# A change to a kernel

A Trainium2 kernel in Tile. Each change is traced through the code before it is run; then its result is given, and at the end why.

## The inputs

From the reference program:

~~~python
D_MODEL = 1024
BATCH = 1
SEQ = 1024
DEPTH = 1
CHUNK = 64
Q_BLOCK = 128
NORM_EPS = 1e-6
MLA_HEADS = 8
MLA_Q_RANK = 384
MLA_KV_RANK = 256
MLA_NOPE = 64
MLA_ROPE = 32
MLA_QK_DIM = MLA_NOPE + MLA_ROPE
MLA_V = 64
ROPE_THETA = 10000.0
FOX_HEADS = 8
FOX_HEAD_DIM = 64
FOX_WIDTH = FOX_HEADS * FOX_HEAD_DIM
SSM_HEADS = 16
SSM_HEAD_DIM = 64
SSM_INNER = SSM_HEADS * SSM_HEAD_DIM
SSM_GROUPS = 2
SSM_STATE = 128
SSM_CONV = 4
SSM_XBC = SSM_INNER + 2 * SSM_GROUPS * SSM_STATE
D_FF = 2816
FFN_CONV = 3
N_BRANCH = 3
MLA_OUT = MLA_HEADS * MLA_V
MLA_IN = MLA_Q_RANK + MLA_KV_RANK + MLA_ROPE
FOX_IN = 3 * FOX_WIDTH + FOX_HEADS
SSM_IN = SSM_INNER + SSM_XBC + SSM_HEADS
GATE_IN = N_BRANCH * D_MODEL
D_IN = MLA_IN + FOX_IN + SSM_IN + GATE_IN
kernel_name = "hybrid_mla_fox_ssd_gated_block"
~~~

The reference program's inputs, by name, type and shape:

~~~text
x: float32 [1, 1024, 1024]
positions: int32 [1, 1024]
norm_mix_g: float32 [1, 1024]
w_in: float32 [1, 1024, 7864]
b_gate: float32 [1, 3072]
mla_q_norm_g: float32 [1, 384]
mla_w_uq: float32 [1, 384, 768]
mla_kv_norm_g: float32 [1, 256]
mla_w_ukv: float32 [1, 256, 1024]
mla_q_gain: float32 [1, 96]
mla_k_gain: float32 [1, 96]
fox_q_gain: float32 [1, 64]
fox_k_gain: float32 [1, 64]
fox_b_f: float32 [1, 8]
ssm_conv_w: float32 [1, 4, 1536]
ssm_conv_b: float32 [1, 1536]
ssm_dt_bias: float32 [1, 16]
ssm_A_log: float32 [1, 16]
ssm_D: float32 [1, 16]
ssm_norm_g: float32 [1, 1024]
w_br_mla: float32 [1, 512, 1024]
w_br_fox: float32 [1, 512, 1024]
w_br_ssm: float32 [1, 1024, 1024]
w_out: float32 [1, 1024, 1024]
norm_ffn_g: float32 [1, 1024]
ffn_w_up: float32 [1, 1024, 5632]
ffn_conv_w: float32 [1, 3, 5632]
ffn_conv_b: float32 [1, 5632]
ffn_w_down: float32 [1, 2816, 1024]
~~~

## The kernel

This version passes the check below. Parts that the changes do not touch are left out, as marked.

~~~python
import math
from contextlib import ExitStack
import numpy as np
import concourse.bass as bass
import concourse.tile as tile
from concourse import mybir
from concourse.masks import make_identity
from concourse._compat import with_exitstack
F32 = mybir.dt.float32
F32R = mybir.dt.float32r
BF16 = mybir.dt.bfloat16
I32 = mybir.dt.int32
AF = mybir.ActivationFunctionType
ALU = mybir.AluOpType
AX = mybir.AxisListType.X
PSUM = bass.MemoryType.PSUM
DRAM = bass.MemoryType.DRAM
P = 128
D = 1024
S = 1024
NT = S // P
NK = D // P
EPS = 1e-6
MAGIC = 12582912.0
RSQRT_MAGIC = 0x5F3759DF
NEG = -1.0e30
C_Q, C_KV, C_FQ, C_F, C_Z, C_XBC, C_DT, C_G = 0, 384, 672, 2208, 2216, 3240, 4776, 4792
FF = 2816
NFF = FF // P
NFH = NFF // 2
def f32(ap):
    return ap.bitcast(F32)
@with_exitstack
def block_kernel(ctx: ExitStack, tc: tile.TileContext, x, positions, norm_mix_g, w_in, b_gate,
# ... lines 35 to 39 left out
    V, A, G, T, SY = nc.vector, nc.scalar, nc.gpsimd, nc.tensor, nc.sync
    def TP(name, bufs, **kw):
        if kw.get("space") != DRAM:
            kw["reuse_waits"] = "tile"
        return tc.tile_pool(name=name, bufs=bufs, **kw)
    cp = ctx.enter_context(TP("const", 1))
    phn = ctx.enter_context(ExitStack())
    hp = phn.enter_context(TP("hn", 1))
# ... lines 48 to 51 left out
    def const(shape, dt, name):
        return (cp if name in keep else cp2).tile(shape, dt, name=name, tag=name)
    def scratch(shape, name, dt=F32):
        return dp.tile(shape, dt, name=name, tag=name)
# ... lines 56 to 69 left out
    cp.tile([P, 8], F32, name="lead", tag="lead")
    rp0 = ctx.enter_context(TP("lead_r", 1, side="right"))
    rp0.tile([P, 24], F32, name="leadr", tag="leadr")
    ident = const([P, P], F32, "ident")
    make_identity(nc, ident)
    cp2.tile([P, 8], F32, name="lead2", tag="lead2")
    identb = const([P, P], BF16, "identb")
    G.tensor_copy(identb, ident)
    ones = const([P, P], F32, "ones")
    G.memset(ones, 1.0)
    tri = const([P, P], F32, "tri")
    G.affine_select(out=tri, in_=ones, compare_op=ALU.is_ge, fill=0.0, base=0,
                    pattern=[[1, P]], channel_multiplier=-1)
    strict = const([P, P], F32, "strict")
    G.affine_select(out=strict, in_=ones, compare_op=ALU.is_gt, fill=0.0, base=0,
                    pattern=[[-1, P]], channel_multiplier=1)
    mssd = const([P, 4, P], BF16, "mssd")
    G.memset(mssd, 0.0)
    G.affine_select(out=mssd, in_=mssd, compare_op=ALU.is_ge, fill=NEG, base=0,
                    pattern=[[0, 4], [1, P]], channel_multiplier=-1)
    mfox = const([P, P], BF16, "mfox")
    G.memset(mfox, 0.0)
    G.affine_select(out=mfox, in_=mfox, compare_op=ALU.is_ge, fill=NEG, base=0,
                    pattern=[[-1, P]], channel_multiplier=1)
    mmla = const([P, P], BF16, "mmla")
    G.memset(mmla, 0.0)
    G.memset(mmla[0:64, 64:128], NEG)
    def bcast(src, n, name, pool=None):
        t = (pool or cp2).tile([P, n], F32, name=name, tag=name, bufs=1)
        SY.dma_start(t, src.partition_broadcast(P))
        return t
    pc_g = const([P, 84], F32, "pc_g")
    pc_f1 = const([P, 88], F32, "pc_f1")
    pc_f2 = const([P, 88], F32, "pc_f2")
    pc_n = const([P, NK], F32, "pc_n")
    gq_col = const([96, 1], F32, "gq_col")
    gk_col = const([96, 1], F32, "gk_col")
    fq_col = const([P, 1], F32, "fq_col")
    fk_col = const([P, 1], F32, "fk_col")
    cnt = [0]
    def uid(s):
        cnt[0] += 1
        return f"{s}_{cnt[0]}"
    def split(h, l, src, he=None, le=None):
        he = he or A
        le = le or V
        i = A.activation(h, src, AF.Copy) if he is A else he.tensor_copy(h, src)
        return i, le.tensor_sub(l, src, f32(h))
    def rsqrt(pool, y, v, n):
        yi = pool.tile([P, n], I32, name=uid("rs_i"), tag="rs_i")
        V.tensor_single_scalar(yi, v.bitcast(I32), 1, op=ALU.logical_shift_right)
        V.tensor_scalar(y.bitcast(I32), yi, -1, RSQRT_MAGIC, op0=ALU.mult, op1=ALU.add)
        vh = pool.tile([P, n], F32, name=uid("rs_v"), tag="rs_v")
        V.tensor_scalar_mul(vh, v, -0.5)
        for _ in range(3):
            t = pool.tile([P, n], F32, name=uid("rs_t"), tag="rs_t")
# ... lines 126 to 131 left out
    def mm3(ps, lh, ll, rh, rl, nk):
        n = 3 * nk
        i = 0
        for k in range(nk):
            for a, b in ((lh, rh), (lh, rl), (ll, rh)):
                T.matmul(ps, a(k), b(k), start=(i == 0), stop=(i == n - 1))
                i += 1
    def alloc_hn():
        h = [hp.tile([P, NK, 512], F32R, name=uid("hnh"), tag=f"hnh{i}") for i in range(2)]
        l = [hp.tile([P, NK, 512], F32R, name=uid("hnl"), tag=f"hnl{i}") for i in range(2)]
        return h, l
    def norm_tile(pool, tag, spool, psp, xt, gbc, h, l, t, ptag):
        wide = t > 1
        if wide:
            xg = pool.tile([P, D], F32, name=uid("xg"), tag="xg", bufs=1)
            G.tensor_mul(xg, xt, gbc)
        xn = pool.tile([P, D], F32, name=uid("xn"), tag=tag)
        ss = spool.tile([P, 1], F32, name=uid("nss"), tag="nss")
        A.activation(xn, xt, AF.Square, accum_out=ss)
        v = spool.tile([P, 1], F32, name=uid("nv"), tag="nv")
        V.tensor_scalar(v, ss, 1.0 / D, EPS, op0=ALU.mult, op1=ALU.add)
        r = spool.tile([P, 1], F32, name=uid("nr"), tag="nr")
        rsqrt(spool, r, v, 1)
        if wide:
            A.activation(xn, xg, AF.Copy, scale=r)
        else:
            V.scalar_tensor_tensor(out=xn, in0=xt, scalar=r, in1=gbc, op0=ALU.mult, op1=ALU.mult)
        half, c0 = t // 4, (t % 4) * P
        for g in range(2):
            pt = psp.tile([P, 4, P], F32, name=uid("pt"), tag=ptag, bufs=2)
# ... lines 162 to 169 left out
    def tok(hl, t):
        half, c0 = t // 4, (t % 4) * P
        return lambda k: hl[half][:, k, c0:c0 + P]
    w_inv = w_in[0].rearrange("(k p) c -> p k c", p=P)
    small = const([P, NT, 24], F32, "small")
    pjp = ExitStack()
    psp = pjp.enter_context(TP("psb", 1, space=PSUM))
    def acc(name="acc", tag="mm"):
        return psp.tile([P, 512], F32, name=uid(name), tag=tag, bufs=4 if tag == "mm" else 2)
    def tps(shape=None):
        return psp.tile(shape or [P, 4, P], F32, name=uid("tp"), tag="tp", bufs=2)
    def rotary(rp):
        def rt():
            return rp.tile([P, NT, 16], F32, name=uid("rt"), tag="rt", bufs=8)
        def rts(a, m, b):
            o = rt()
            G.tensor_scalar(o, a, float(m), float(b), op0=ALU.mult, op1=ALU.add)
            return o
        def radd(a, b):
            o = rt()
            G.tensor_add(o, a, b)
            return o
        def rround(a, m):
            return rts(rts(a, m, MAGIC), 1.0, -MAGIC)
        pos_i = rp.tile([P, NT], I32, name="pos_i", tag="pos_i", bufs=1)
        SY.dma_start(pos_i, positions.rearrange("o (t p) -> p (o t)", p=P))
        pos_f = rp.tile([P, NT], F32, name="pos_f", tag="pos_f", bufs=1)
        tc.keep_in_program_order(G.tensor_copy(pos_f, pos_i))
        invt = rp.tile([P, 16], F32, name="invt", tag="invt", bufs=1)
# ... lines 199 to 201 left out
        ang = rt()
        G.tensor_mul(ang, pos_f.unsqueeze(2).to_broadcast([P, NT, 16]),
                     invt.unsqueeze(1).to_broadcast([P, NT, 16]))
        TWO_PI = 2.0 * math.pi
        def parts(c):
            p1 = round(c * 2.0 ** 8) / 2.0 ** 8
            p2 = round((c - p1) * 2.0 ** 19) / 2.0 ** 19
            return p1, p2, c - p1 - p2
        CP = parts(TWO_PI)
        def reduced(n, c):
            k = rround(n, c / TWO_PI)
            r = None
            for pc, p2 in zip(parts(c), CP):
                d = radd(rts(n, pc, 0.0), rts(k, -p2, 0.0))
                r = d if r is None else radd(r, d)
            return r
# ... lines 218 to 231 left out
        rc = rt()
        V.tensor_scalar(rc, r, lim, -lim, op0=ALU.min, op1=ALU.max)
        ra = rt()
        V.scalar_tensor_tensor(out=ra, in0=rc, scalar=-1.0, in1=rc, op0=ALU.mult, op1=ALU.max)
        hpi = rp.tile([P, 1], F32, name="hpi", tag="hpi", bufs=1)
        G.memset(hpi, math.pi / 2)
        A.activation(sin, rc, AF.Sin)
        A.activation(cos, ra, AF.Sin, bias=hpi, scale=-1.0)
    def columns(rp):
        pr = rp.tile([84, P], F32, name="pr_g", tag="pr", bufs=1)
# ... lines 242 to 244 left out
        pt = psp.tile([P, 84], F32, name="pcp", tag="tp", bufs=2)
        T.transpose(pt, pr, ident[0:84, 0:84])
        A.activation(pc_g, pt, AF.Copy, scale=0.5)
        for dst, srcs in ((pc_f1, (ffn_conv_w[:, 0, :], ffn_conv_w[:, 1, :])),
                          (pc_f2, (ffn_conv_w[:, 2, :], ffn_conv_b))):
            pr = rp.tile([88, P], F32, name=uid("pr_f"), tag="pr", bufs=1)
            for i, s in enumerate(srcs):
                SY.dma_start(pr[44 * i:44 * i + 44, :], s.rearrange("o (r p) -> (o r) p", p=P))
            pt = psp.tile([P, 88], F32, name=uid("pcp"), tag="tp", bufs=2)
            T.transpose(pt, pr, ident[0:88, 0:88])
            A.activation(dst, pt, AF.Copy)
        pr = rp.tile([NK, P], F32, name="pr_n", tag="prn", bufs=1)
        SY.dma_start(pr, ssm_norm_g.rearrange("o (r p) -> (o r) p", p=P))
        pt = psp.tile([P, NK], F32, name="pcn", tag="tp", bufs=2)
# ... lines 259 to 272 left out
    cos = chp.tile([P, NT, 16], F32, name="cos", tag="cos")
    sin = chp.tile([P, NT, 16], F32, name="sin", tag="sin")
    ssk = chp.tile([P, P], F32, name="ssk", tag="ssk")[:, 0:NT]
    krs = chp.tile([P, NT, 32], F32, name="krs", tag="krs")
    def four(n):
        return chp.tile([P, 4, 5, P], F32R, name=uid(n), tag=n)
# ... lines 279 to 282 left out
    with ExitStack() as p0:
# ... lines 284 to 288 left out
        def wsplit(pool, tag, shape, pieces):
            h = pool.tile(shape, F32R, name=tag + "h", tag=tag + "h", bufs=1)
            l = pool.tile(shape, F32R, name=tag + "l", tag=tag + "l", bufs=1)
            for k, c0, c1, srcs in pieces:
                raw = mp.tile([P, 1, 512], F32, name=uid("raw"), tag="raw", bufs=3)[:, 0, :]
                for a, b, src in srcs:
                    SY.dma_start(raw[:, a:b], src)
                split(h[:, k, c0:c1], l[:, k, c0:c1], raw[:, 0:c1 - c0])
            return h, l
        def load_x(t):
            xt = ap_.tile([P, D], F32, name=uid("xt"), tag="xt", bufs=3)
            SY.dma_start(xt, x[0, t * P:(t + 1) * P, :])
            xts.append(xt)
        w1h, w1l = (mp.tile([P, NK, 384], F32R, name=n, tag=n, bufs=1) for n in ("w1h", "w1l"))
        w2h, w2l = (mp.tile([P, NK, 312], F32R, name=n, tag=n, bufs=1) for n in ("w2h", "w2l"))
        def load_cols(k0, k1, c0=0, c1=672):
            if k1 <= 6:
                raw = wraw[k0 // 3][:, k0 % 3:k0 % 3 + k1 - k0, :]
            elif k1 == 7:
                raw = mp.tile([P, 1, 672], F32, name=uid("raw"), tag="sq", bufs=1)
            else:
                raw = mp.tile([P, 1, 512], F32, name=uid("raw"), tag="raw", bufs=3)[:, :, 0:c1 - c0]
            SY.dma_start(raw, w_inv[:, k0:k1, C_Q + c0:C_Q + c1])
            return k0, k1, c0, c1, raw
        def split_cols(k0, k1, c0, c1, raw):
            if c0 == 0:
                split(w1h[:, k0:k1, :], w1l[:, k0:k1, :], raw[:, :, 0:384])
            if c1 == 672:
                split(w2h[:, k0:k1, 0:288], w2l[:, k0:k1, 0:288], raw[:, :, 384 - c0:672 - c0])
# ... lines 318 to 322 left out
        rfd = mp.tile([P, NK, 24], F32, name="rfd", tag="rfd", bufs=1)
# ... lines 324 to 333 left out
        for t in range(NT):
# ... lines 335 to 347 left out
            sq = mp.tile([P, 672], F32, name=uid("sq"), tag="sq", bufs=1)
            ss = mp.tile([P, 2], F32, name=uid("ss"), tag="ss")
# ... lines 350 to 354 left out
            v = mp.tile([P, 2], F32, name=uid("v2"), tag="v2")
            V.tensor_scalar(v[:, 0:1], ss[:, 0:1], 1.0 / 384, EPS, op0=ALU.mult, op1=ALU.add)
            V.tensor_scalar(v[:, 1:2], ss[:, 1:2], 1.0 / 256, EPS, op0=ALU.mult, op1=ALU.add)
            r = mp.tile([P, 2], F32, name=uid("r2"), tag="r2")
            rsqrt(mp, r, v, 2)
            cn = mp.tile([P, 640], F32, name=uid("cn"), tag="cn", bufs=1)
# ... lines 361 to 379 left out
    def f32r_halves(w):
        return w.rearrange("p a b c -> p (a b c)")[:, 0:NK * 256].rearrange("p (k c) -> p k c", c=256)
    def load_v(h, l, c0):
        for k in range(0, NK, 2):
            raw = fvp.tile([P, 2, 256], F32, name=uid("raw"), tag="vr", bufs=2)
            SY.dma_start(raw, w_inv[:, k:k + 2, C_FQ + 1024 + c0:C_FQ + 1280 + c0])
            split(h[:, k:k + 2, :], l[:, k:k + 2, :], raw)
        return h, l
    def values(t, c0, vt):
        vh, vl = vcols[c0 // 256]
        p = acc("fxv", "mv")[:, 0:256]
        mm3(p, tok(hnh, t), tok(hnl, t), lambda k: vh[:, k, :], lambda k: vl[:, k, :], NK)
        split(vt[:, :, 0:64], vt[:, :, 64:128], p.rearrange("p (h d) -> p h d", d=64))
        SY.dma_start(fv_d[t * P:(t + 1) * P, c0 // 64:c0 // 64 + 4, :], f32(vt))
    raws = []
    def load512(c0):
        for k in range(0, NK, 2):
            if c0 == C_Z:
                raw = zrp.tile([P, 2, 512], F32, name=uid("raw"), tag="zr", bufs=4)
            else:
                raw = f32(fpl.tile([P, 2, 512], F32R, name=uid("raw"), tag=("wh", "wl")[k // 2 % 2]))
            SY.dma_start(raw, w_inv[:, k:k + 2, c0:c0 + 512])
            raws.append((k, raw))
    def heads_turn(t, qn, kn):
        for src, col, dsts in ((qn, gq_col, (q_h, q_l)), (kn, gk_col, (k_h, k_l))):
            for g in range(2):
# ... lines 406 to 408 left out
                sh = mp.tile([96, 4, P], F32R, name=uid("sh"), tag="sh")
                sl = mp.tile([96, 4, P], F32R, name=uid("sl"), tag="sl")
# ... lines 411 to 415 left out
    with ExitStack() as pm:
# ... lines 417 to 421 left out
        def rope(eng, dst, src, t, n):
            c = cos[:, t:t + 1, :].to_broadcast([P, n, 16])
            s = sin[:, t:t + 1, :].to_broadcast([P, n, 16])
            a, b = src[:, :, 0:16], src[:, :, 16:32]
            for op, o, u, w in ((eng.tensor_sub, dst[:, :, 0:16], c, s), (eng.tensor_add, dst[:, :, 16:32], s, c)):
                t1, t2 = (mp.tile([P, n, 16], F32, name=uid("rp"), tag=f"rp{i}_{n}", bufs=1) for i in (1, 2))
                eng.tensor_mul(t1, a, u)
                eng.tensor_mul(t2, b, w)
                op(o, t1, t2)
        vcols = [load_v(*(fvp.tile([P, NK, 256], F32R, name=n, tag=n) for n in ("vh", "vl")), 0)]
        for t in range(NT):
            if t == 5:
                vcols.append(load_v(*(f32r_halves(four(n)) for n in ("chA", "clA")), 256))
            qn = mp.tile([P, 8, 96], F32, name=uid("qn"), tag="qn")
            kv = mp.tile([P, 8, 64], F32, name=uid("kv"), tag="kv")
            vv = mp.tile([P, 8, P], F32R, name=uid("vv"), tag="vv", bufs=1)
# ... lines 438 to 453 left out
            sq = mp.tile([P, 8, 96], F32, name=uid("sq"), tag="sq", bufs=1)
            A.activation(sq, qn, AF.Square)
            ssq = mp.tile([P, 16], F32, name=uid("ssq"), tag="ssq")
            V.reduce_sum(ssq[:, 0:8], sq, axis=AX)
            kn = mp.tile([P, 8, 96], F32, name=uid("kn"), tag="kn")
# ... lines 459 to 461 left out
            vq = mp.tile([P, 16], F32, name=uid("vq"), tag="vq")
            V.tensor_scalar(vq, ssq, 1.0 / 96, EPS, op0=ALU.mult, op1=ALU.add)
            rq = mp.tile([P, 16], F32, name=uid("rq"), tag="rq")
# ... lines 465 to 467 left out
            qr = mp.tile([P, 8, 32], F32, name=uid("qr"), tag="qr", bufs=1)
            G.tensor_mul(qr, qn[:, :, 64:96], grq.unsqueeze(1).to_broadcast([P, 8, 32]))
            rope(G, qn[:, :, 64:96], qr, t, 8)
            krg = mp.tile([P, 1, 32], F32, name=uid("krg"), tag="krg", bufs=1)
            G.tensor_mul(krg, krs[:, t:t + 1, :], grk.unsqueeze(1))
            krr = mp.tile([P, 1, 32], F32, name=uid("krr"), tag="krr", bufs=1)
# ... lines 474 to 477 left out
        for i in range(NT + 3):
            values(i % NT, i // NT * 256, fvp.tile([P, 4, P], F32R, name=uid("fv"), tag="fv", bufs=2))
# ... lines 480 to 482 left out
        for t in range(3, NT):
            values(t, 256, zrp.tile([P, 4, P], F32R, name=uid("fv"), tag="fv", bufs=4))
# ... lines 485 to 487 left out
    def set512(n):
        return [xp.tile([P, NK, 512], F32R, name=uid(i), tag=f"{i}{n % 2}", bufs=1) for i in ("w5h", "w5l")]
    w5 = [set512(n) for n in (1, 0)][::-1]
    sets = [0]
    def split512():
        k, raw = raws.pop(0)
        if k == 0:
            sets[0] += 1
            if sets[0] > 2:
                w5.append(set512(sets[0] - 1))
        h, l = w5[sets[0] - 1]
        split(h[:, k:k + 2, :], l[:, k:k + 2, :], raw)
# ... lines 500 to 510 left out
    b24 = fp.tile([P, 24], F32, name="b24", tag="b24")
    SY.dma_start(b24[:, 0:8], fox_b_f[0].partition_broadcast(P))
    SY.dma_start(b24[:, 8:24], ssm_dt_bias[0].partition_broadcast(P))
    def ft(n, shape=(P, NT, 24), d=F32):
        return fp.tile(list(shape), d, name=n, tag=n)
# ... lines 516 to 518 left out
    def gate_sums():
        V.tensor_add(yv, small, b24.unsqueeze(1).to_broadcast([P, NT, 24]))
        V.scalar_tensor_tensor(out=yn, in0=yv, scalar=-1.0, in1=yv, op0=ALU.mult, op1=ALU.min)
# ... lines 522 to 531 left out
        V.scalar_tensor_tensor(out=q_, in0=q_, scalar=1.0, in1=s_, op0=ALU.add, op1=ALU.mult)
        V.tensor_scalar_max(mn[:, :, 8:24], yv[:, :, 8:24], 0.0)
        V.scalar_tensor_tensor(out=dt, in0=q_[:, :, 8:24], scalar=2.0, in1=mn[:, :, 8:24],
                               op0=ALU.mult, op1=ALU.add)
        V.tensor_scalar_min(mn[:, :, 0:8], yv[:, :, 0:8], 0.0)
        V.scalar_tensor_tensor(out=lf, in0=q_[:, :, 0:8], scalar=-2.0, in1=mn[:, :, 0:8],
                               op0=ALU.mult, op1=ALU.add)
# ... lines 539 to 543 left out
        V.scalar_tensor_tensor(out=dtA, in0=dt, scalar=-1.0,
                               in1=Ab.unsqueeze(1).to_broadcast([P, NT, 16]), op0=ALU.mult, op1=ALU.mult)
        dv = dtA.rearrange("p t h -> p (t h)")
        yield
        F = ft("F", (P, NT, 8))
# ... lines 549 to 555 left out
        Fh, Fl = (fpl.tile([8, S], F32R, name=n, tag="t4", bufs=4) for n in ("Fh", "Fl"))
# ... lines 557 to 565 left out
        neg = fp.tile([8, P], F32, name="neg", tag="neg")
# ... lines 567 to 588 left out
        ct = fp.tile([P, 2, P], F32R, name="ct", tag="ct")
        split(ct[:, 0, :], ct[:, 1, :], pt)
        SY.dma_start(cum_d.rearrange("a r s -> r a s"), f32(ct))
    with px:
        def down_sums(k):
            w1, w2, s12, s34 = (fpl.tile([P, 2, 512], F32, name=uid("ws"), tag="t4", bufs=4) for _ in range(4))
            for w, r in ((w1, k), (w2, k + NFH)):
                tc.keep_in_program_order(SY.dma_start(
                    w, ffn_w_down[0, r * P:r * P + P, :].rearrange("p (b c) -> p b c", b=2)))
            G.tensor_sub(s12[:, 0, :], w1[:, 1, :], w1[:, 0, :])
            G.tensor_sub(s34[:, 0, :], w2[:, 1, :], w1[:, 1, :])
            G.tensor_sub(s12[:, 1, :], w2[:, 1, :], s12[:, 0, :])
            G.tensor_sub(s34[:, 1, :], w2[:, 0, :], s12[:, 1, :])
            SY.dma_start(wsum_d[k, :, 0:2, :], s12)
            SY.dma_start(wsum_d[k, :, 2:4, :], s34)
# ... lines 604 to 606 left out
        def turned(which, t, qn):
# ... lines 608 to 611 left out
            sh = xp.tile([P, 4, P], F32R, name=uid("fsh"), tag="fsh", bufs=2)
            sl = xp.tile([P, 4, P], F32R, name=uid("fsl"), tag="fsl", bufs=2)
# ... lines 614 to 620 left out
        with tc.manual_schedule(engines={mybir.EngineType.PE, mybir.EngineType.DVE, mybir.EngineType.Activation}):
            for i, which in enumerate((3, 0, 1, 4)):
                wh, wl = w5[i]
                for t in range(NT):
# ... lines 625 to 637 left out
                    if which > 2:
                        th = xp.tile([P, 512], F32, name=uid("th"), tag="fsq")
                        A.activation(th, p, AF.Tanh, scale=0.5)
                        zt = xp.tile([P, 512], F32, name=uid("zt"), tag="fqn")
# ... lines 642 to 644 left out
                    else:
                        sq = xp.tile([P, 512], F32, name=uid("fsq"), tag="fsq")
                        A.activation(sq, p, AF.Square)
                        ss = xp.tile([P, 8], F32, name=uid("fss"), tag="fss")
                        V.reduce_sum(ss, sq.rearrange("p (h d) -> p h d", d=64), axis=AX)
                        v = xp.tile([P, 8], F32, name=uid("fv8"), tag="fv8")
                        V.tensor_scalar(v, ss, 1.0 / 64, EPS, op0=ALU.mult, op1=ALU.add)
                        r = xp.tile([P, 8], F32, name=uid("fr8"), tag="fr8")
                        rsqrt(xp, r, v, 8)
                        qn = xp.tile([P, 8, 64], F32, name=uid("fqn"), tag="fqn")
                        V.tensor_mul(qn, p.rearrange("p (h d) -> p h d", d=64),
                                     r.unsqueeze(2).to_broadcast([P, 8, 64]))
                        waiting.append((units, which, t, qn))
    pf.close()
    pjp.close()
    def load_w(pool, src, nk=NK, he=None, le=None):
        raw = pool.tile([P, nk, P], F32, name=uid("wr"), tag="wr")
        SY.dma_start(raw, src)
        h = pool.tile([P, nk, P], F32R, name=uid("wh"), tag="wh")
        l = pool.tile([P, nk, P], F32R, name=uid("wl"), tag="wl")
        split(h, l, raw, he, le)
        return h, l
# ... lines 667 to 670 left out
    def later(us, fn):
        h = [clk[0] + us, uid(""), fn]
        queue.append(h)
        return h
    def run_until(us):
        while queue:
            h = min(queue, key=lambda e: e[0])
            if h[0] > us:
                return
            queue.remove(h)
            h[2]()
    def force(h):
        if h is not None and any(e is h for e in queue):
            run_until(h[0])
    class Ring:
        def __init__(self, pool, shape, dt, tag, bufs):
            self.a = (pool, shape, dt, tag, bufs)
            self.last = []
        def get(self):
            pool, shape, dt, tag, bufs = self.a
            if len(self.last) >= bufs:
                force(self.last[-bufs][0])
            self.last.append([None])
            return pool.tile(shape, dt, name=uid(tag), tag=tag, bufs=bufs), self.last[-1]
# ... lines 695 to 697 left out
    def fill_load(c0):
        raw, rl = f_wr.get()
        SY.dma_start(raw, w_inv[:, :, c0:c0 + P])
        h, _ = f_wh.get()
        l, _ = f_wl.get()
        later(4.0, lambda: A.activation(h, raw, AF.Copy))
        rl[0] = later(5.3, lambda: V.tensor_sub(l, raw, f32(h)))
        return h, l, rl
# ... lines 706 to 708 left out
        def step(us, fn):
            h = later(t[0], fn)
            t[0] += us
            return h
        def tap(d, c0, c1):
            w = pc_g[:, 24 + 12 * (3 - d) + j:25 + 12 * (3 - d) + j]
            return lambda: V.scalar_tensor_tensor(out=a[:, c0:c1], in0=u[:, c0 - d:c1 - d], scalar=w,
                                                  in1=a[:, c0:c1], op0=ALU.mult, op1=ALU.add)
        def out(c0, c1):
            return lambda: V.scalar_tensor_tensor(out=u[:, c0:c1], in0=u[:, c0:c1], scalar=1.0, in1=a[:, c0:c1],
                                                  op0=ALU.add, op1=ALU.mult)
# ... lines 720 to 763 left out
    fill = all_fill()
    owed = [0.0]
    def advance(gen):
        c = next(gen, None)
        if c is not None:
            clk[0] += c
            run_until(clk[0])
        return c
    def merge(streams, fill_us):
        st = [[e[0], max(e[1], 0.01), 0.0, e[2] if len(e) > 2 else 0.0] for e in streams]
# ... lines 774 to 789 left out
    def load_head(pool, br, h):
        o = Head()
        o.br, o.h = br, h
        t = [pool.tile([P, S], F32R, name=uid(n), tag=n) for n in ("qk0", "qk1", "qk2", "qk3")]
# ... lines 794 to 804 left out
    def load_values(pool, o):
        o.vv = pool.tile([P, NT, P], F32R, name=uid("vv"), tag="vv")
        SY.dma_start(f32(o.vv), (v_d, fv_d)[o.br].rearrange("(t p) h c -> p t h c", p=P)[:, :, o.h, :])
    def row_chunks(i):
        n = i + 1
        if n <= 4:
            return [(0, n * P)]
        c = (n + 1) // 2 if n < 8 else 4
        return [(0, c * P), (c * P, n * P)]
# ... lines 814 to 844 left out
        def norm():
            if two:
                V.tensor_add(rs[:, 2:3], rs[:, 0:1], rs[:, 1:2])
            V.reciprocal(rs[:, 3:4], rs[:, 2:3] if two else rs[:, 0:1])
            G.tensor_scalar(p_[:, 0:n * P], p_[:, 0:n * P], rs[:, 3:4], 0.0, op0=ALU.mult, op1=ALU.add)
# ... lines 850 to 852 left out
    def scores(o, jp, pn):
        for i in (2 * jp, 2 * jp + 1):
            yield from score_row(o, i, pn)
    def values(o, jp, pn):
        po = o_acc[:, jp % 2, :]
        def pv(kp, th, tl):
            full = kp < jp
            k0, k1 = 2 * kp, 2 * kp + 1
            T.matmul(po, o.vv[:, k0, :], th[:, 0:256], start=kp == 0, stop=False)
            if full:
                T.matmul(po, o.vv[:, k1, :], th[:, 256:512], start=False, stop=False)
                T.matmul(po, o.vv[:, k1, :], tl[:, 256:512], start=False, stop=False)
            else:
                T.matmul(po[0:64, 128:256], o.vv[:, k1, 0:64], th[:, 256:384], start=False, stop=False)
                T.matmul(po[0:64, 128:256], o.vv[:, k1, 64:128], th[:, 256:384], start=False, stop=False)
                T.matmul(po[0:64, 128:256], o.vv[:, k1, 0:64], tl[:, 256:384], start=False, stop=False)
            T.matmul(po, o.vv[:, k0, :], tl[:, 0:256], start=False, stop=not full)
        def done():
            o1, l1 = a_o1.get()
            o2, l2 = a_o2.get()
            later(0.3, lambda: A.activation(o1, po[64:128, :], AF.Copy))
            o_last[jp % 2] = later(0.31, lambda: A.activation(o2, po[0:64, :], AF.Copy))
            def fin():
                V.tensor_add(o2, o2, o1)
                SY.dma_start(att_d[o.br][o.h * 64:o.h * 64 + 64, jp * 256:jp * 256 + 256], o2)
            l1[0] = l2[0] = later(2.2, fin)
        for _, rl in pn:
            force(rl[0])
        for kp in range(jp + 1):
# ... lines 882 to 891 left out
            pl[0] = later(c + 0.6, lambda th=th, tl=tl, pt=pt, off=off: V.tensor_sub(
                tl[:, :off], pt[:, :off], f32(th[:, :off])))
            pend.append((pv, kp, th, tl, pl, jp, done if kp == jp else None))
            yield c
            if len(pend) > PVLAG:
                run_pv()
                yield 0.44
    PVLAG = 2
    pend = []
    o_last = [None, None]
    def run_pv():
        pv, kp, th, tl, pl, jp, done = pend.pop(0)
        force(pl[0])
        if kp == 0:
            force(o_last[jp % 2])
        pv(kp, th, tl)
        if done is not None:
            done()
    def cost_s(jp, n=3):
        return sum(n * max(b - a, 256) / 2400 for i in (2 * jp, 2 * jp + 1) for a, b in row_chunks(i)) + 0.1
    def cost_v(jp):
        return 0.88 * jp + 0.33 + 0.39
    FILL_ATT = 1.0
    FILL_SSD = [11.0] * 8 + [11.0, 15.0]
    with ExitStack() as pt__:
        atp = pt__.enter_context(TP("atp", 2))
        psp = pt__.enter_context(TP("psa", 1, space=PSUM))
        atp_lead = atp.tile([P, 64], F32, name="lead4", tag="lead4", bufs=1)
# ... lines 920 to 926 left out
        o_acc = psp.tile([P, 2, 256], F32, name="o", tag="o")
        with tc.manual_schedule(engines={mybir.EngineType.PE, mybir.EngineType.DVE}):
# ... lines 929 to 934 left out
            for n in range(len(units) + 2):
                st, share = [], 0.0
                if n < len(units):
                    hn_, jp = units[n]
# ... lines 939 to 942 left out
                    pn = []
                    done.append((heads[hn_], jp, pn))
                    share += cost_s(jp)
                    st.append((scores(heads[hn_], jp, pn), cost_s(jp, len(heads[hn_].passes))))
                if n >= 2:
                    share += cost_v(done[n - 2][1])
                    st.append((values(*done[n - 2]), cost_v(done[n - 2][1])))
                merge(st, FILL_ATT * share)
            while pend:
                run_pv()
# ... lines 953 to 955 left out
    with ExitStack() as ps__:
# ... lines 957 to 962 left out
        for r in (0, 4):
            G.affine_select(out=ind, in_=ind, compare_op=ALU.not_equal, fill=-1.0, base=-r,
                            pattern=[[-1, 4], [0, P]], channel_multiplier=1)
        seg_r = [pool.tile([P, 4, P], F32R, name=f"segr{q}", tag=f"segr{q}", bufs=1) for q in range(4)]
        seg_l = [pool.tile([P, 4, P], F32R, name=f"segl{q}", tag=f"segl{q}", bufs=1) for q in range(2)]
        for t in seg_r:
            V.tensor_copy(t, ind)
        for t in seg_l:
            V.tensor_copy(t, ones.unsqueeze(1).to_broadcast([P, 4, P]))
        def seg_cols(c, q):
            SY.dma_start(f32(seg_r[q][8:10, :, :]), cum_d[:, 16 * c + 4 * q:16 * c + 4 * q + 4, :])
        def seg_rows(c):
            for a in range(2):
                SY.dma_start(f32(seg_l[c % 2][4 * a:4 * a + 4, :, :]),
                             cum_d[a, 16 * c:16 * c + 16, :].rearrange("(q h) s -> h q s", h=4))
        def load_bc(o, c):
            o.bc = pool.tile([P, 4, P], F32, name=uid("bc"), tag="bc", bufs=3)
            SY.dma_start(o.bc, xbc_d[8:12, :, c * P:c * P + P].rearrange("j p s -> p j s"))
        def load_xs(o, c):
            o.xs, _ = f_t4.get()
            o.xs = o.xs.rearrange("p (j s) -> p j s", j=8)
            SY.dma_start(o.xs, xbc_d[0:8, :, c * P:c * P + P].rearrange("j p s -> p j s"))
        def hb(t, c, hs=slice(0, 16)):
            return t[:, c, hs].unsqueeze(2).to_broadcast([P, hs.stop - hs.start, 64])
        def ssd_a(o, c):
            if c + 1 < NT:
                seg_rows(c + 1)
                load_bc(obj[c + 1], c + 1)
            xT = pool.tile([P, D], F32, name=uid("xT"), tag="xT", bufs=1)
            for g in range(2):
                pt = psp.tile([P, 512], F32, name=uid("stp"), tag="ts", bufs=2)
                for j in range(4):
                    T.transpose(pt[:, j * P:j * P + P], o.xs[:, 4 * g + j, :], ident)
                A.activation(xT[:, 512 * g:512 * g + 512], pt, AF.Copy)
                yield 0.44
            if c + 1 < NT:
                load_xs(obj[c + 1], c + 1)
            xv = xT.rearrange("p (h d) -> p h d", d=64)
            o.xdt = pool.tile([P, 16, 64], F32, name=uid("xdt"), tag="xdt")
            V.tensor_mul(o.xdt, xv, hb(dt, c))
            o.xdd = pool.tile([P, 16, 64], F32, name=uid("xdd"), tag="xdd", bufs=1)
            V.tensor_mul(o.xdd, xv, hb(dend, c))
            o.y = pool.tile([P, 16, 64], F32, name=uid("y"), tag="y", bufs=3)
            V.tensor_mul(o.y, xv, Db.unsqueeze(2).to_broadcast([P, 16, 64]))
            o.E = []
            o.bT = pool.tile([P, 2, P], F32, name=uid("bT"), tag="bT")
            for g in range(2):
                hs = slice(8 * g, 8 * g + 8)
                pcb = psp.tile([P, 512], F32, name=uid("pcb"), tag="seg", bufs=2)
                T.matmul(pcb[:, 0:P], o.bc[:, g, :], o.bc[:, 2 + g, :], start=True, stop=True)
                cbm = pool.tile([P, P], F32, name=uid("cbm"), tag="cbm")
                T.transpose(pcb[:, P:2 * P], o.bc[:, g, :], ident)
                V.tensor_mul(cbm, pcb[:, 0:P], tri)
                A.activation(o.bT[:, g, :], pcb[:, P:2 * P], AF.Copy)
                yield 0.33
                for q in range(2):
                    pse = psp.tile([P, 512], F32, name=uid("pse"), tag="seg", bufs=2)
                    T.matmul(pse, seg_l[c % 2][:, 2 * g + q, :], seg_r[2 * g + q].rearrange("r h i -> r (h i)"),
                             start=True, stop=False)
                    T.matmul(pse, identb, mssd.rearrange("p h i -> p (h i)"), start=False, stop=True)
                    if c + 1 < NT:
                        seg_cols(c + 1, 2 * g + q)
                    E = pool.tile([P, 4, P], F32, name=uid("E"), tag="E", bufs=8)
                    A.activation(E, pse.rearrange("p (h i) -> p h i", h=4), AF.Exp)
                    V.tensor_mul(E, E, cbm.unsqueeze(1).to_broadcast([P, 4, P]))
                    o.E.append(E)
                    yield 0.43
        def ssd_b(o, c, prev):
            zt, _ = f_t4.get()
            SY.dma_start(zt, z_d[c * P:c * P + P, :])
            for g in range(2):
                hs = slice(8 * g, 8 * g + 8)
                py = psp.tile([P, 8, 64], F32, name=uid("py"), tag="py", bufs=2)
                for q in range(2):
                    for hh in range(4):
                        T.matmul(py[:, 4 * q + hh, :], o.E[2 * g + q][:, hh, :],
                                 o.xdt[:, 8 * g + 4 * q + hh, :], start=True, stop=True)
                    if q == 0:
                        yield 0.88
                V.tensor_add(o.y[:, hs, :], o.y[:, hs, :], py)
                yield 0.88
                if prev is not None:
                    po = psp.tile([P, 512], F32, name=uid("pof"), tag="ts", bufs=2)
                    T.matmul(po, o.bc[:, 2 + g, :], prev.hst[:, hs, :], start=True, stop=True)
                    tmp = pool.tile([P, 8, 64], F32, name=uid("yo"), tag="yo", bufs=1)
                    V.tensor_mul(tmp, po.rearrange("p (h d) -> p h d", d=64), hb(ea, c, hs))
                    V.tensor_add(o.y[:, hs, :], o.y[:, hs, :], tmp)
                    yield 0.86
            if c + 1 < NT:
                o.hst = pool.tile([P, 16, 64], F32, name=uid("hst"), tag="hst")
                for g in range(2):
                    hs = slice(8 * g, 8 * g + 8)
                    ps_ = psp.tile([P, 512], F32, name=uid("pst"), tag="ts", bufs=2)
                    T.matmul(ps_, o.bT[:, g, :], o.xdd[:, hs, :], start=True, stop=True)
                    psv = ps_.rearrange("p (h d) -> p h d", d=64)
                    if prev is None:
                        V.tensor_copy(o.hst[:, hs, :], psv)
                    else:
                        V.tensor_mul(o.hst[:, hs, :], prev.hst[:, hs, :], hb(cdec, c, hs))
                        V.tensor_add(o.hst[:, hs, :], o.hst[:, hs, :], psv)
                    yield 0.86
            yf = o.y.rearrange("p h d -> p (h d)")
            V.scalar_tensor_tensor(out=yf, in0=yf, scalar=0.5, in1=zt, op0=ALU.mult, op1=ALU.mult)
            o.yT = pool.tile([P, 8, P], F32, name=uid("yT"), tag="yT", bufs=1)
            ss = pool.tile([P, 1], F32, name=uid("yss"), tag="yss")
            A.activation(o.yT.rearrange("p j s -> p (j s)"), yf, AF.Square, accum_out=ss)
            v = pool.tile([P, 1], F32, name=uid("yv1"), tag="yv1")
            V.tensor_scalar(v, ss, 1.0 / D, EPS, op0=ALU.mult, op1=ALU.add)
            r = pool.tile([P, 1], F32, name=uid("yr1"), tag="yr1")
            rsqrt(pool, r, v, 1)
            A.activation(yf, yf, AF.Copy, scale=r)
        def ssd_c(o, c):
            yf = o.y.rearrange("p h d -> p (h d)")
            for g in range(2):
                pt = psp.tile([P, 512], F32, name=uid("stp"), tag="ts", bufs=2)
                for j in range(4):
                    T.transpose(pt[:, j * P:j * P + P], yf[:, (4 * g + j) * P:(4 * g + j + 1) * P], ident)
                A.activation(o.yT[:, 4 * g:4 * g + 4, :], pt.rearrange("p (j s) -> p j s", j=4), AF.Copy)
                yield 0.44
            SY.dma_start(ys_d[:, :, c * P:c * P + P].rearrange("j p s -> p j s"), o.yT)
        with tc.manual_schedule(engines={mybir.EngineType.PE}):
            obj = {c: Head() for c in range(NT)}
            load_bc(obj[0], 0)
            seg_rows(0)
            for q in range(4):
                seg_cols(0, q)
            load_xs(obj[0], 0)
            merge([], 10.0)
            for c in range(NT + 2):
                st = []
                if c < NT:
                    st.append((ssd_a(obj[c], c), 3.26))
                if 0 <= c - 2 < NT:
                    st.append((ssd_c(obj[c - 2], c - 2), 0.88, 0.6 if c <= NT else 0.9))
                if 0 <= c - 1 < NT:
                    st.append((ssd_b(obj[c - 1], c - 1, obj.get(c - 2)), 6.6, 0.25 if c < NT else 0.1))
                merge(st, FILL_SSD[c])
            for _ in range(4):
                if advance(fill) is None:
                    break
    mix.close()
    with ExitStack() as pe_:
        mgs = [pe_.enter_context(TP(f"mg{i}", 1)) for i in range(4)]
        mp_ = pe_.enter_context(TP("mgp", 1))
        psp = pe_.enter_context(TP("pse", 6, space=PSUM))
        merged = [mgs[j // 2].tile([P, S], F32, name=f"mg{j}", tag=f"mg{j}") for j in range(NK)]
        while advance(fill) is not None:
            pass
        run_until(clk[0] + 100.0)
        mh, ml = alloc_hn()
        for b, wsrc, nk in ((1, w_br_fox, 4), (0, w_br_mla, 4), (2, w_br_ssm, 8)):
            ah, al = [], []
            for k in range(nk):
                raw = fpl.tile([P, S], F32, name=uid("ar"), tag="t4", bufs=4)
                SY.dma_start(raw, ys_d[k] if b == 2 else att_d[b][k * P:k * P + P, :])
                h = mp_.tile([P, S], F32R, name=uid("ah"), tag="ah", bufs=8)
                l = mp_.tile([P, S], F32R, name=uid("al"), tag="al", bufs=8)
                if b == 2:
                    A.activation(h, raw, AF.Copy, scale=pc_n[:, k:k + 1])
                    V.scalar_tensor_tensor(out=l, in0=raw, scalar=pc_n[:, k:k + 1], in1=f32(h),
                                           op0=ALU.mult, op1=ALU.subtract)
                else:
                    split(h, l, raw)
                ah.append(h)
                al.append(l)
            wv = wsrc[0].rearrange("(k p) c -> p k c", p=P)
            for j in range(NK):
                wh, wl = load_w(fpl, wv[:, :, j * P:j * P + P], nk)
                g = fpl.tile([P, S], F32, name=uid("gl"), tag="t4", bufs=4)
                SY.dma_start(g, g_d[b][j])
                for half in range(2):
                    hs = slice(512 * half, 512 * half + 512)
                    ps = psp.tile([P, 512], F32, name=uid("ybr"), tag="half")
# ... lines 1136 to 1142 left out
                    if b == 2:
                        V.tensor_add(m, m, g[:, hs])
                        i0 = A.activation(mh[half][:, j, :], m, AF.Copy, scale=0.5)
                        i1 = V.scalar_tensor_tensor(out=ml[half][:, j, :], in0=m, scalar=0.5,
                                                    in1=f32(mh[half][:, j, :]), op0=ALU.mult, op1=ALU.subtract)
# ... lines 1148 to 1152 left out
    def whl():
        turn[0] += 1
        pool, bufs = (fp3, 1) if turn[0] % 3 == 0 else (fpl, 2)
        return (pool.tile([P, NK, P], F32R, name=uid(n), tag=n, bufs=bufs) for n in ("wh", "wl"))
    pt3 = ExitStack()
    t3p = pt3.enter_context(TP("t3p", 1, side="right"))
    T3f = t3p.tile([P, 4, 512], F32, name="T3f", tag="T3f")
    psp = ctx.enter_context(TP("psf", 1, space=PSUM))
    h2h, h2l = mh, ml
    def norm2(t, xt):
        xn = fpl.tile([P, D], F32, name=uid("xn"), tag="t4", bufs=4)
        ss = t3p.tile([P, 1], F32, name=uid("nss"), tag="nss", bufs=2)
        A.activation(xn, xt, AF.Square, accum_out=ss)
        v = t3p.tile([P, 1], F32, name=uid("nv"), tag="nv", bufs=2)
        V.tensor_scalar(v, ss, 1.0 / D, EPS, op0=ALU.mult, op1=ALU.add)
        r = t3p.tile([P, 1], F32, name=uid("nr"), tag="nr", bufs=2)
        rsqrt(t3p, r, v, 1)
        V.scalar_tensor_tensor(out=xn, in0=xt, scalar=r, in1=gff, op0=ALU.mult, op1=ALU.mult)
# ... lines 1171 to 1173 left out
        for g in range(2):
            pt = psp.tile([P, 4, P], F32, name=uid("pt"), tag="mm", bufs=2)
            for j in range(4):
                k = 4 * g + j
                T.transpose(pt[:, j, :], xn[:, k * P:(k + 1) * P], ident)
            pts.append(pt)
            if half == 0 or g == 1:
                hs = h2h[half][:, 4 * g:4 * g + 4, cs]
                A.activation(hs, pt, AF.Copy)
                V.tensor_sub(h2l[half][:, 4 * g:4 * g + 4, cs], pt, f32(hs))
        if half == 1:
            b12 = xrp.tile([P, 4, P], F32, name=uid("b12"), tag="b12", bufs=1)
# ... lines 1186 to 1194 left out
    def raws(i):
        out_ = []
        if i % 2 and i > 1:
            two = t3p.tile([P, 2, NK, P], F32, name=uid("wr2"), tag="T3f")
        for n, j in enumerate((i, i + NFF)):
            if i % 2 and i > 1:
                raw = two[:, n]
            else:
                raw = fpl.tile([P, NK, P], F32, name=uid("wr"), tag="wr", bufs=2)
            SY.dma_start(raw, upv[:, :, j * P:j * P + P])
            out_.append(raw)
        return out_
    def halves(raw, n=NK):
        if n == 4:
            h, l = (upb.tile([P, n, P], F32R, name=uid(t), tag=t) for t in ("h22", "l22"))
        else:
            h, l = whl()
        split(h, l, raw)
        return h, l
    def product(ps, hl, k0, rh, rl, first=True):
        n = 0
        for k in range(4):
            h, l = hl[0][:, k0 + k, :], hl[1][:, k0 + k, :]
            for a, b in ((h, rh[k]), (h, rl[k]), (l, rh[k])):
                T.matmul(ps, a, b, start=first and n == 0, stop=n == 11, skip_group_check=not first)
                n += 1
    def bank(name):
        return psp.tile([P, 512], F32, name=uid(name), tag="up", bufs=6)
    pairs = list(range(NFF))
    FIRST = 4
# ... lines 1225 to 1230 left out
    for nh in range(2):
        hl = []
        for kk in range(2):
            h, l = (ops[4 if nh else 2 * kk + i].tile([P, 4, 512], F32R, name=uid(n), tag=f"{n}{nh}{kk}")
                    for i, n in enumerate(("woh", "wol")))
            hl.append((h, l))
            for k in range(0, 4, 2):
                late = nh == 0 and kk == 1
                raw = fpl.tile([P, 2, 512], F32, name=uid("raw"), tag="t4" if late else "wr", bufs=4 if late else 2)
# ... lines 1240 to 1253 left out
    FORDER = (1, 2, 0, 3)
    units = [(t, nh) for nh in range(2) for t in range(3)] + [(t, nh) for t in range(3, NT) for nh in range(2)]
    head = [psp.tile([P, 512], F32, name=uid("wo"), tag="up", bufs=6) for _ in range(3)]
    def wo_part(p, t, nh, k0, k1):
        th, tl = tok(mh, t), tok(ml, t)
        for k in range(k0, k1):
            for i, (a, b) in enumerate(((th(k), oh[nh][k]), (th(k), ol[nh][k]), (tl(k), oh[nh][k]))):
                T.matmul(p, a, b, start=k == 0 and i == 0, stop=k == NK - 1 and i == 2)
    for t in range(3):
        wo_part(head[t], t, 0, 0, 4)
    for t, nh in units:
        ns = slice(512 * nh, 512 * nh + 512)
        if nh == 0 and 4 <= t < 4 + FIRST:
# ... lines 1267 to 1270 left out
            else:
                raw = fpl.tile([P, NK, P], F32, name=uid("wr"), tag="t4", bufs=4)
                SY.dma_start(raw, upv[:, :, pairs[n] * P:pairs[n] * P + P])
            first[n] = halves(raw) if n < 3 else raw
        if nh == 0:
            x2r[t] = xrp.tile([P, D], F32, name=uid("x2"), tag="x2", bufs=4)
            SY.dma_start(x2r[t], x[0, t * P:(t + 1) * P, :])
        early = nh == 0 and t < 3
        p = head[t] if early else psp.tile([P, 512], F32, name=uid("wo"), tag="up", bufs=6)
# ... lines 1280 to 1285 left out
    def rows(t, k0):
        return [t[:, k0 + k, :] for k in range(4)]
# ... lines 1288 to 1290 left out
    def p1(n):
        a_[n] = bank("ua")
        product(a_[n], first[n], 0, *B11)
# ... lines 1294 to 1299 left out
    def sums(ri, rj):
        S12 = upb.tile([P, NK, P], F32, name=uid("S12"), tag="S12")
        G.tensor_add(S12[:, 0:4, :], rj[:, 0:4, :], rj[:, 4:8, :])
        G.tensor_sub(S12[:, 4:8, :], S12[:, 0:4, :], ri[:, 0:4, :])
        S34 = upb.tile([P, NK, P], F32, name=uid("S34"), tag="S34")
        G.tensor_sub(S34[:, 0:4, :], ri[:, 0:4, :], rj[:, 0:4, :])
        G.tensor_sub(S34[:, 4:8, :], ri[:, 4:8, :], S12[:, 4:8, :])
        return S12, S34
    def keep_p1(n):
        done_[n] = upb.tile([P, S], F32, name=uid("cg"), tag="cg", bufs=FIRST)
        A.activation(done_[n][:, 512:], a_[n], AF.Copy)
    def p2(n):
        product(a_[n], first[n], 4, *B21, first=False)
        A.activation(done_[n][:, 0:512], a_[n], AF.Copy)
# ... lines 1314 to 1319 left out
    cbh = cbp.tile([P, 12, 512], F32R, name="cbh", tag="cbh")
    cbl = cbp.tile([P, 12, 512], F32R, name="cbl", tag="cbl")
# ... lines 1322 to 1324 left out
    def t_split(t):
        for k in range(4):
            i = A.activation(t[0][k], tf[k], AF.Copy)
            if t is not T3:
                tc.keep_in_program_order(i)
            V.tensor_sub(t[1][k], tf[k], f32(t[0][k]))
    def t_sums(second):
        for k in range(4):
            if second:
                V.tensor_add(tf[k], tf[k], f32(B11[0][k]))
                V.tensor_add(tf[k], tf[k], f32(B11[1][k]))
            else:
                V.tensor_sub(tf[k], f32(B21[0][k]), tf[k])
                V.tensor_add(tf[k], tf[k], f32(B21[1][k]))
    def tmp(name, bufs=1):
        return upa.tile([P, 512], F32, name=uid(name), tag=name, bufs=bufs)
    def finish_pair(i, cg, cv):
        av = []
        for j, c in ((i, cg), (i + NFF, cv)):
            a = fpl.tile([P, S], F32, name=uid("fa"), tag="t4", bufs=4)
# ... lines 1345 to 1360 left out
    cv = fpl.tile([P, S], F32, name=uid("cv"), tag="t4", bufs=4)
# ... lines 1362 to 1377 left out
    for n, i in list(enumerate(pairs))[1:]:
# ... lines 1379 to 1382 left out
        else:
            hA = halves(ri)
            cg = upb.tile([P, S], F32, name=uid("cg"), tag="cg", bufs=FIRST)
# ... lines 1386 to 1415 left out
        X = tmp("X", 2)
        V.tensor_add(X, b0, e1)
        product(d0, h22, 0, *T4, first=False)
        cv = fpl.tile([P, S], F32, name=uid("cv"), tag="t4", bufs=4)
        if not early:
            A.activation(cg[:, 0:512], a0, AF.Copy)
        Y = tmp("Y")
# ... lines 1423 to 1433 left out
    def ablock(r, c, k):
        return act_d[k + NFH * c, :, 512 * r:512 * r + 512]
    EARLY, LAST = 3, 3
    dr, sp = [None], [None]
    kept = {}
    def load_step(n):
        name, k = steps[n // NFH], n % NFH
        early = n < EARLY
        if early:
            h, l = (e.rearrange("p k s -> p (k s)") for e in whl())
            raw = fpl.tile([P, S], F32, name=uid("dr"), tag="wr" if n < 2 else "t4", bufs=2 if n < 2 else 4)
        else:
            h, l = (dr[0].tile([P, S], F32R, name=uid("dr"), tag=t, bufs=5) for t in ("dh", "dl"))
            raw = dr[0].tile([P, S + 512], F32, name=uid("dr"), tag="dr", bufs=5)
        x0, w0, *x1 = (raw[:, 512 * i:512 * i + 512] for i in range(2 if early else 3))
        src = raw[:, 0:S]
        if name == "P5":
            kept[k] = sp[0].tile([P, S], F32, name=uid("sk"), tag=f"sk{k}")
# ... lines 1452 to 1476 left out
    def group(name):
        out_ = []
        for m in range(4):
            tg, bf = ("mm", 2) if m < 2 and name != "P5" else ("up", 6)
            out_.append(psp.tile([P, 512], F32, name=uid("dn"), tag=tg, bufs=bf))
        return out_
    def residual(m, r, c):
        t = ep.tile([P, 512], F32, name=uid("x2"), tag="x2", bufs=8)
        SY.dma_start(t, x2_d[4 * r + m, :, 512 * c:512 * c + 512])
        return t
    def store(t, m, r, c):
        r0 = 512 * r + m * P
        SY.dma_start(out[0, r0:r0 + P, 512 * c:512 * c + 512], t)
    X_ = [ep.tile([P, 512], F32, name=f"dX{m}", tag=f"dX{m}") for m in range(4)]
    Y_ = [ep.tile([P, 512], F32, name=f"dY{m}", tag=f"dY{m}") for m in range(4)]
# ... lines 1492 to 1542 left out
_INS = ['x', 'positions', 'norm_mix_g', 'w_in', 'b_gate', 'mla_q_norm_g', 'mla_w_uq', 'mla_kv_norm_g',
# ... lines 1544 to 1546 left out
_OUTS = [((1, 1024, 1024), 'float32')]
def kernel(**inputs):
# ... lines 1549 to 1554 left out
    for name in _INS:
        a = np.ascontiguousarray(inputs[name])
        arrays[f"in_{name}_dram"] = a
        args.append(nc.dram_tensor(f"in_{name}_dram", a.shape, _mybir.dt.from_np(a.dtype), kind="ExternalInput").ap())
    for i, (shape, dtype) in enumerate(_OUTS):
        d = _mybir.dt.from_np(np.dtype(dtype))
        args.append(nc.dram_tensor(f"out_{i}_dram", shape, d, kind="ExternalOutput").ap())
# ... lines 1562 to 1566 left out
~~~

## The check

Each version is built for the chip and then run in the instruction-level simulator with its race detector on. The run must end, and the outputs must be finite and agree with the reference within bounds. A version can fail by a data race, a semaphore race, a deadlock, NaN or inf, wrong values, a read of memory that it has not written, or a refusal by the build. The simulator fills memory that was never written with NaN and refuses most reads of bytes that still belong to an earlier tile. Tile gives a tile its slot at its first write; tiles of one tag take their slots in the order in which the code first writes them, while other ready work may be reordered; a deadlock over slots is found when the kernel is built.

## Change 1, to the kernel above

~~~diff
--- before.py
+++ after.py
@@ -83,10 +83,6 @@
     strict = const([P, P], F32, "strict")
     G.affine_select(out=strict, in_=ones, compare_op=ALU.is_gt, fill=0.0, base=0,
                     pattern=[[-1, P]], channel_multiplier=1)
-    mssd = const([P, 4, P], BF16, "mssd")
-    G.memset(mssd, 0.0)
-    G.affine_select(out=mssd, in_=mssd, compare_op=ALU.is_ge, fill=NEG, base=0,
-                    pattern=[[0, 4], [1, P]], channel_multiplier=-1)
     mfox = const([P, P], BF16, "mfox")
     G.memset(mfox, 0.0)
     G.affine_select(out=mfox, in_=mfox, compare_op=ALU.is_ge, fill=NEG, base=0,
@@ -1018,15 +1014,15 @@
                 for q in range(2):
                     pse = psp.tile([P, 512], F32, name=uid("pse"), tag="seg", bufs=2)
                     T.matmul(pse, seg_l[c % 2][:, 2 * g + q, :], seg_r[2 * g + q].rearrange("r h i -> r (h i)"),
-                             start=True, stop=False)
-                    T.matmul(pse, identb, mssd.rearrange("p h i -> p (h i)"), start=False, stop=True)
+                             start=True, stop=True)
                     if c + 1 < NT:
                         seg_cols(c + 1, 2 * g + q)
                     E = pool.tile([P, 4, P], F32, name=uid("E"), tag="E", bufs=8)
-                    A.activation(E, pse.rearrange("p (h i) -> p h i", h=4), AF.Exp)
+                    A.activation(E, pse.rearrange("p (h i) -> p h i", h=4), AF.Relu, scale=-1.0)
+                    A.activation(E, E, AF.Exp, scale=-1.0)
                     V.tensor_mul(E, E, cbm.unsqueeze(1).to_broadcast([P, 4, P]))
                     o.E.append(E)
-                    yield 0.43
+                    yield 0.22
         def ssd_b(o, c, prev):
             zt, _ = f_t4.get()
             SY.dma_start(zt, z_d[c * P:c * P + P, :])
@@ -1091,7 +1087,7 @@
             for c in range(NT + 2):
                 st = []
                 if c < NT:
-                    st.append((ssd_a(obj[c], c), 3.26))
+                    st.append((ssd_a(obj[c], c), 2.42))
                 if 0 <= c - 2 < NT:
                     st.append((ssd_c(obj[c - 2], c - 2), 0.88, 0.6 if c <= NT else 0.9))
                 if 0 <= c - 1 < NT:
~~~

### Trace

1. The hunks, in order.
 - Hunk 1 removes const `mssd`, BF16 `[P, 4, P]` (1024 bytes per partition), with its `G.memset` and `G.affine_select`.
 - Hunk 2a: the `pse` matmul (tag "seg", bufs 2, one bank) goes from `stop=False` to `stop=True`, and the `identb` x `mssd` matmul goes.
 - Hunk 2b: one Exp from `pse` becomes `Relu` with `scale=-1.0` into `E` (tag "E", bufs 8), then an in-place `Exp` with `scale=-1.0`.
 - Hunk 2c: `yield 0.43` becomes `yield 0.22`.
 - Hunk 3: the cost of `ssd_a` given to `merge` goes from 3.26 to 2.42.

2. Does any reader of `mssd` remain? The printed lines name it only in the removed definition and the removed matmul. The attention masks are `mfox` and `mmla`, which stay. `keep` is in left-out lines 48 to 51; `const` tests only `name in keep`, so a leftover name there changes nothing. `identb` is still written by `G.tensor_copy(identb, ident)`. The other left-out lines cannot be searched. Space falls by 1 KiB.

3. What does `pse` now hold? `seg_r` begins as `ind`, in which -1.0 goes where the partition equals h (base 0) or 4 + h (base -4). The initial fill of `ind` is left out. `seg_cols` writes rows 8 and 9 with both parts of cum for the chunk's four heads. `seg_l` begins as ones, and `seg_rows` writes rows 0-3 with part 0 and rows 4-7 with part 1. For output partition j and column (h, i), the indicator rows give -cum[h, j] and rows 8, 9 give +cum[h, i]. So x = cum_i - cum_j, as before, without -1e30 in the upper part.

4. Which pairs count? The removed select kept 0 where i - p >= 0, and `tri` keeps one where i - p >= 0: the same pattern `[[1, P]]`, base 0, multiplier -1. Both keep i >= j.

5. What sign has x there? `dtA` is `dt` times -1.0 times `Ab`, and `dt` is a softplus form: 2.0 times `q_` plus the positive part. The making of `Ab` and the sum into `cum_d` is left out. The block's decay and the old unclamped Exp both suit positive `Ab`, so cum falls with the index and x <= 0 for i >= j. Then Relu(-x) = -x and Exp(-(-x)) = exp(x), the old value. On the diagonal a rounding residue above zero is clamped to exp(0) = 1, a difference of rounding size.

6. What of i < j, where the mask has gone? Here x >= 0, perhaps large enough to overflow an unclamped Exp. With x = 200: Relu(-200) = 0, Exp(0) = 1. With x = -200 in the kept part: Relu gives 200, Exp(-200) gives 0. So `E` lies in [0, 1] and cannot be inf. The next line multiplies by `cbm`, made by `V.tensor_mul(cbm, pcb[:, 0:P], tri)`, which is zero for i < j because `pcb` is finite. 1 times 0 is 0, what exp(-1e30) times 0 gave. No inf times zero arises.

7. Is the mask applied for all four heads? `cbm.unsqueeze(1).to_broadcast([P, 4, P])` covers every head of the tile, for q = 0 and 1, g = 0 and 1. All four `E` tiles of a chunk are covered.

8. PSUM flags: `start=True, stop=True` in one matmul clears the bits of the bank and overwrites 512 fp32 columns, 2048 bytes. Nothing accumulates onto `pse` later. `pcb` shares the tag but is another tile in another slot. Its matmul and transpose are unchanged.

9. Same-engine order on ScalarE: the new Exp reads what Relu just wrote. The Trainium skill warns that a same-engine read after write needs a semaphore. Both name tile `E`, so Tile tracks the RAW and WAW pair and emits the wait; this section's `manual_schedule` holds PE alone. Exact in-place overlap with unit stride has each element read before its own write. `pse` is now released by Relu, its only reader. Relu and Exp are legal ScalarE functions with an immediate scale, input in PSUM or SBUF and output in SBUF; the skill puts relu in the exp set as well.

10. Do the yields agree with the cost? Old: 2 x 0.44 + 2 x 0.33 + 4 x 0.43 = 3.26. New: 0.88 + 0.66 + 4 x 0.22 = 2.42. Consistent.

11. Can the changed PE interleaving deadlock? "ts" tiles in `ssd_a`, `ssd_b` and `ssd_c` are written and read out before the following yield, and so are "seg" tiles. "py" crosses one yield, but only `ssd_b` uses it. `E`: four per chunk, 8 slots. At c = 0 slots 0-3, at c = 1 slots 4-7; at c = 2 slots 0-3 are reused, whose readers ran in `ssd_b(obj[0], 0)` a merge earlier. At c = 7 the previous users are chunk 5, read at c = 6. `merge` is partly left out; this takes each stream to finish within its call.

12. `xdd`, bufs=1: chunk c's write waits for the "pst" matmuls of chunk c-1 in the same merge. No PE instruction of that merge needs `xdd` of c, and DVE is free to order other ready work. `yT`, bufs=1, waits on `ssd_c(c-2)`, whose transposes need `y` of c-2 only. Both are independent of the interleaving.

13. Seg buffers: `seg_cols(c + 1, ...)` still follows the matmul reading that `seg_r`; `seg_rows(c + 1)` writes the other `seg_l`, last read in chunk c-1. At c = 7 neither is issued. Unchanged order, tracked WAR.

14. The t4 ring is shared with the fill. `load_xs` follows two yields of 0.44, now 0.88/2.42 = 36% into the stream against 27%, so xs of c+1 is taken later and held over less fill. `zt` is still consumed inside its own merge. Fill ops delayed by the smaller clock advance are caught by `force` in `Ring.get`, and `run_until(clk[0] + 100.0)` drains the rest. `all_fill` is left out, so a slot cycle there cannot be excluded, though no printed line shows one.

15. Weighing: no certain fault was found. The riskiest point is the unmasked upper part feeding Exp, closed by the Relu clamp plus the `tri` product in `cbm`. The second is the shifted fill interleaving around t4. The forecast is that this version passes, with a small remaining risk of a deadlock over slots.

Verdict before the run: it passes the check (chance of passing: 88 in 100).

### Result

The version passed the check. It also gave the right result on a Trainium2 chip.

## Why change 1 passed

A near version produced NaN or inf:

~~~text
NonfiniteError: dt.float32@pse_3792_11284_set:[[512, 128], [1, 512]]_acted has 14967 nonfinite elements, 22.83782958984375%
~~~

From that version to this one:

~~~diff
--- before.py
+++ after.py
@@ -1019,7 +1019,7 @@
                         seg_cols(c + 1, 2 * g + q)
                     E = pool.tile([P, 4, P], F32, name=uid("E"), tag="E", bufs=8)
-                    A.activation(E, pse.rearrange("p (h i) -> p h i", h=4), AF.Exp)
-                    V.scalar_tensor_tensor(out=E, in0=E, scalar=1.0, in1=cbm.unsqueeze(1).to_broadcast([P, 4, P]),
-                                           op0=ALU.min, op1=ALU.mult)
+                    A.activation(E, pse.rearrange("p (h i) -> p h i", h=4), AF.Relu, scale=-1.0)
+                    A.activation(E, E, AF.Exp, scale=-1.0)
+                    V.tensor_mul(E, E, cbm.unsqueeze(1).to_broadcast([P, 4, P]))
                     o.E.append(E)
                     yield 0.22
@@ -1088,5 +1088,5 @@
                 st = []
                 if c < NT:
-                    st.append((ssd_a(obj[c], c), 3.26))
+                    st.append((ssd_a(obj[c], c), 2.42))
                 if 0 <= c - 2 < NT:
                     st.append((ssd_c(obj[c - 2], c - 2), 0.88, 0.6 if c <= NT else 0.9))
~~~

Without `mssd`, the part of `pse` with i < j holds a positive cum difference that can overflow Exp. The near version, by its removed lines, fed `pse` straight to `AF.Exp`. Its message names the activated value of a `pse` tile, `pse_3792_11284_set...acted`, with 14967 of 128 x 512 = 65536 elements nonfinite, 22.84%. That is below the 8128/16384 = 49.6% that lies strictly above the diagonal, as fits overflow only where the difference is large; that those elements are all there is likely, not printed.

Its later `op0=ALU.min` with 1.0 came too late: the simulator had refused the activation's own result. That this rule looks at each activation comes from the message.

Here `AF.Relu, scale=-1.0` first turns every positive difference into 0, so `AF.Exp, scale=-1.0` sees an argument of at most 0 and `E` stays within 0 and 1. For i >= j, where cum does not rise, Relu passes the negated difference and Exp restores the old value. The zeros of `tri` in `V.tensor_mul(cbm, pcb[:, 0:P], tri)` then remove the ones of the upper part. In the kernel before the change, `mssd` with `NEG` kept that Exp finite.

The trace in hindsight. The forecast was right. Step 6 decided it: it named the unclamped Exp as the danger and closed it with the Relu, and step 4 matched `tri` to the removed mask. No step that carries the verdict is found false; one clause of step 8 is too strong. Each g writes three "seg" tiles over two slots, so a `pse` can take the slot that a `pcb` had, after its readers are done; the `start=True` of its matmul makes that harmless. The recounts agree: 0.88 + 0.66 + 0.88 = 2.42, 0.88/3.26 = 27%, 0.88/2.42 = 36%, and `mssd` took 1024 bytes. Step 5 rested on the left-out making of `Ab` and of cum; the right values bear out its sign. Steps 11 and 14 leaned on the left-out parts of `merge` and `all_fill`; the pass settles their doubt about a slot deadlock for this version. Step 2's search for readers of `mssd` in unseen lines is settled by the build.

To carry over. When an additive mask before Exp is replaced by a multiplicative one after it, check that the Exp argument is bounded before the activation, since a clamp on its output comes after the simulator's nonfinite check. Check too that the remaining mask keeps the same index pairs.
